# PSUM banks handed out from per-phase rings of single-slot tags, and the second-group projection pair computed one output tile at a time

A Trainium2 kernel in Tile, reviewed for correctness before it was run.

## The reference

~~~python
import jax, jax.numpy as jnp
from jax import lax
import numpy as np
D_MODEL = 2048
BATCH = 1
SEQ = 1024
DEPTH = 1
DEC_BATCH = 1
DEC_SEQ = 256
PAST_LEN = 128
GRID_W = 64
NA_HEADS = 8
NA_HEAD_DIM = 128
NA_WIDTH = NA_HEADS * NA_HEAD_DIM
NA_WIN_ROWS = 8
NA_WIN_COLS = 16
ML_HEADS = 4
ML_HEAD_DIM = 256
ML_WIDTH = ML_HEADS * ML_HEAD_DIM
ML_CHUNK = 64
ML_CONV_W = 5
MIX_WIDTH = NA_WIDTH + ML_WIDTH
N_GATE_COLS = 2 * 2 * ML_HEADS
PROJ_COLS = 4 * NA_WIDTH + 5 * ML_WIDTH + N_GATE_COLS
RMS_EPS = 1e-6
kernel_name = 'hymba_na2d_mlstm_bidir_encoder'
def rmsnorm(x, w):
    xf = x.astype(jnp.float32)
    y = xf * lax.rsqrt(jnp.mean(xf * xf, axis=-1, keepdims=True) + RMS_EPS)
    return (y * w.astype(jnp.float32)).astype(x.dtype)
def window_start(i, win, n):
    return jnp.clip(i - win // 2, 0, n - win)
def neighbourhood_attention(q, k, v, rpb):
    B, T, H, Dh = q.shape
    rows = T // GRID_W
    wr = min(NA_WIN_ROWS, rows)
    wc = NA_WIN_COLS
    qg = q.reshape(B, rows, GRID_W, H, Dh)
    kg = k.reshape(B, rows, GRID_W, H, Dh)
    vg = v.reshape(B, rows, GRID_W, H, Dh)
    cols = jnp.arange(GRID_W)
    col_idx = window_start(cols, wc, GRID_W)[:, None] + jnp.arange(wc)[None, :]
    col_off = col_idx - cols[:, None] + (NA_WIN_COLS - 1)
    rpb_cols = rpb[:, :, col_off]
    scale = Dh ** -0.5
    def row_block(r):
        rs = window_start(r, wr, rows)
        kb = lax.dynamic_slice_in_dim(kg, rs, wr, axis=1)
        vb = lax.dynamic_slice_in_dim(vg, rs, wr, axis=1)
        kw = kb[:, :, col_idx]
        vw = vb[:, :, col_idx]
        qr = lax.dynamic_index_in_dim(qg, r, axis=1, keepdims=False)
        row_off = rs + jnp.arange(wr) - r + (NA_WIN_ROWS - 1)
        bias = jnp.take(rpb_cols, row_off, axis=1)
        s = jnp.einsum('bchd,bicjhd->bhcij', qr, kw, preferred_element_type=jnp.float32) * scale
        s = s + jnp.transpose(bias, (0, 2, 1, 3))[None].astype(jnp.float32)
        p = jax.nn.softmax(s.reshape(B, H, GRID_W, wr * wc), axis=-1).reshape(s.shape).astype(v.dtype)
        return jnp.einsum('bhcij,bicjhd->bchd', p, vw)
    out = lax.map(row_block, jnp.arange(rows))
    return jnp.transpose(out, (1, 0, 2, 3, 4)).reshape(B, T, H * Dh)
def mlstm_one_direction(q, k, v, log_i, log_f):
    B, T, H, D = q.shape
    L = ML_CHUNK
    NC = T // L
    qc = q.reshape(B, NC, L, H, D)
    kc = k.reshape(B, NC, L, H, D)
    vc = v.reshape(B, NC, L, H, D)
    ic = log_i.reshape(B, NC, L, H)
    fc = log_f.reshape(B, NC, L, H)
    b = jnp.cumsum(fc, axis=2)
    g = b[:, :, -1]
    a = g[:, :, None] - b + ic
    m_loc = jnp.max(a, axis=2)
    kw = kc * jnp.exp(a - m_loc[:, :, None])[..., None]
    kv_chunk = jnp.einsum('bnlhd,bnlhe->bnhde', kw, vc)
    k_chunk = jnp.sum(kw, axis=2)
    def step(carry, inp):
        C, n, m = carry
        g_c, m_c, kv_c, k_c = inp
        m_new = jnp.maximum(g_c + m, m_c)
        s_old = jnp.exp(g_c + m - m_new)
        s_cur = jnp.exp(m_c - m_new)
        C_new = s_old[..., None, None] * C + s_cur[..., None, None] * kv_c
        n_new = s_old[..., None] * n + s_cur[..., None] * k_c
        return (C_new, n_new, m_new), (C, n, m)
    init = (jnp.zeros((B, H, D, D), q.dtype), jnp.zeros((B, H, D), q.dtype), jnp.zeros((B, H), q.dtype))
    xs = (jnp.moveaxis(g, 1, 0), jnp.moveaxis(m_loc, 1, 0), jnp.moveaxis(kv_chunk, 1, 0), jnp.moveaxis(k_chunk, 1, 0))
    _, (C_prev, n_prev, m_prev) = lax.scan(step, init, xs)
    C_prev = jnp.moveaxis(C_prev, 0, 1)
    n_prev = jnp.moveaxis(n_prev, 0, 1)
    m_prev = jnp.moveaxis(m_prev, 0, 1)
    bh = jnp.swapaxes(b, 2, 3)
    ih = jnp.swapaxes(ic, 2, 3)
    lower = jnp.tril(jnp.ones((L, L), dtype=bool))
    d_log = jnp.where(lower, bh[..., :, None] - bh[..., None, :] + ih[..., None, :], -jnp.inf)
    inter = bh + m_prev[..., None]
    m_row = jnp.maximum(inter, jnp.max(d_log, axis=-1))
    p = jnp.exp(d_log - m_row[..., None]) * jnp.einsum('bnlhd,bnshd->bnhls', qc, kc)
    e_inter = jnp.exp(inter - m_row)
    num = e_inter[..., None] * jnp.einsum('bnlhd,bnhde->bnhle', qc, C_prev) + jnp.einsum('bnhls,bnshe->bnhle', p, vc)
    den = e_inter * jnp.einsum('bnlhd,bnhd->bnhl', qc, n_prev) + jnp.sum(p, axis=-1)
    h = num / jnp.maximum(jnp.abs(den), jnp.exp(-m_row))[..., None]
    return jnp.swapaxes(h, 2, 3).reshape(B, T, H, D)
def bidirectional_mlstm(q, k, v, gates):
    log_i = gates[:, :, :, 0]
    log_f = jax.nn.log_sigmoid(gates[:, :, :, 1])
    h_fwd = mlstm_one_direction(q, k, v, log_i[:, :, 0], log_f[:, :, 0])
    rev = lambda t: jnp.flip(t, axis=1)
    h_bwd = rev(mlstm_one_direction(rev(q), rev(k), rev(v), rev(log_i[:, :, 1]), rev(log_f[:, :, 1])))
    return h_fwd + h_bwd
def centred_depthwise_conv(x, w, b):
    C = x.shape[-1]
    pad = ML_CONV_W // 2
    y = lax.conv_general_dilated(x, w[:, None, :].astype(x.dtype), window_strides=(1,), padding=[(pad, pad)],
                                 dimension_numbers=('NWC', 'WIO', 'NWC'), feature_group_count=C)
    return y + b.astype(x.dtype)
def hybrid_layer(x, norm_w, w_in, na_rpb, conv_w, conv_b, gate_b, head_norm_w, w_out):
    B, T, _ = x.shape
    f32 = jnp.float32
    hn = rmsnorm(x, norm_w)
    proj = jnp.einsum('btd,dp->btp', hn, w_in)
    cuts = [int(c) for c in np.cumsum([NA_WIDTH] * 4 + [2 * ML_WIDTH, ML_WIDTH, ML_WIDTH, ML_WIDTH])]
    na_q, na_k, na_v, na_g, ml_qk, ml_v, ml_o, ml_z, ml_gp = jnp.split(proj, cuts, axis=-1)
    att = neighbourhood_attention(na_q.reshape(B, T, NA_HEADS, NA_HEAD_DIM), na_k.reshape(B, T, NA_HEADS, NA_HEAD_DIM),
                                  na_v.reshape(B, T, NA_HEADS, NA_HEAD_DIM), na_rpb)
    att = (att * jax.nn.silu(na_g)).astype(x.dtype)
    qk = jax.nn.silu(centred_depthwise_conv(ml_qk, conv_w, conv_b))
    mq, mk = jnp.split(qk, 2, axis=-1)
    mq = mq.reshape(B, T, ML_HEADS, ML_HEAD_DIM).astype(f32)
    mk = mk.reshape(B, T, ML_HEADS, ML_HEAD_DIM).astype(f32) * (ML_HEAD_DIM ** -0.5)
    mv = ml_v.reshape(B, T, ML_HEADS, ML_HEAD_DIM).astype(f32)
    gates = ml_gp.astype(f32).reshape(B, T, 2, 2, ML_HEADS) + gate_b.astype(f32)
    h = bidirectional_mlstm(mq, mk, mv, gates)
    h = rmsnorm(h, head_norm_w.reshape(ML_HEADS, ML_HEAD_DIM)).reshape(B, T, ML_WIDTH)
    mem = (h * jax.nn.sigmoid(ml_o.astype(f32)) * jax.nn.silu(ml_z.astype(f32))).astype(x.dtype)
    mixed = jnp.concatenate([att, mem], axis=-1)
    return x + jnp.einsum('btm,md->btd', mixed, w_out)
def setup_inputs(seed: int = 0) -> dict:
    key = jax.random.key(seed)
    ks = jax.random.split(key, 12)
    nrm = jax.random.normal
    x_prompt = nrm(ks[0], (BATCH, SEQ, D_MODEL), jnp.float32)
    x_sample = nrm(ks[1], (DEC_BATCH, DEC_SEQ, D_MODEL), jnp.float32)
    ln_w = 1.0 + 0.02 * nrm(ks[2], (DEPTH, D_MODEL), jnp.float32)
    w_in = nrm(ks[3], (DEPTH, D_MODEL, PROJ_COLS), jnp.float32) * (D_MODEL ** -0.5)
    na_rpb = 0.1 * nrm(ks[4], (DEPTH, NA_HEADS, 2 * NA_WIN_ROWS - 1, 2 * NA_WIN_COLS - 1), jnp.float32)
    ml_conv_w = nrm(ks[5], (DEPTH, ML_CONV_W, 2 * ML_WIDTH), jnp.float32) * (ML_CONV_W ** -0.5)
    ml_conv_b = 0.02 * nrm(ks[6], (DEPTH, 2 * ML_WIDTH), jnp.float32)
    ig_b = 0.1 * nrm(ks[7], (DEPTH, 2, 1, ML_HEADS), jnp.float32)
    fg_b = jnp.linspace(3.0, 6.0, ML_HEADS, dtype=jnp.float32)[None, None, None, :] + 0.1 * nrm(ks[8], (DEPTH, 2, 1, ML_HEADS), jnp.float32)
    ml_gate_b = jnp.concatenate([ig_b, fg_b], axis=2)
    ml_norm_w = 1.0 + 0.02 * nrm(ks[9], (DEPTH, ML_WIDTH), jnp.float32)
    w_out = nrm(ks[10], (DEPTH, MIX_WIDTH, D_MODEL), jnp.float32) * (MIX_WIDTH ** -0.5)
    final_norm_w = 1.0 + 0.02 * nrm(ks[11], (D_MODEL,), jnp.float32)
    return {'x_prompt': x_prompt, 'x_sample': x_sample, 'ln_w': ln_w, 'w_in': w_in, 'na_rpb': na_rpb,
            'ml_conv_w': ml_conv_w, 'ml_conv_b': ml_conv_b, 'ml_gate_b': ml_gate_b, 'ml_norm_w': ml_norm_w,
            'w_out': w_out, 'final_norm_w': final_norm_w}
def reference(x_prompt, x_sample, ln_w, w_in, na_rpb, ml_conv_w, ml_conv_b, ml_gate_b, ml_norm_w, w_out, final_norm_w):
    def trunk(x):
        for l in range(DEPTH):
            x = hybrid_layer(x, ln_w[l], w_in[l], na_rpb[l], ml_conv_w[l], ml_conv_b[l], ml_gate_b[l], ml_norm_w[l], w_out[l])
        return rmsnorm(x, final_norm_w)
    y_prompt = trunk(x_prompt)
    y_sample = trunk(x_sample)
    return (y_prompt, y_sample)
_drawn_inputs = setup_inputs
def setup_inputs(seed=0):
    import zlib
    import numpy as np
    out = dict(_drawn_inputs(seed))
    spreads = {}
    factors = {'ln_w': 6.038, 'na_rpb': 7.48, 'ml_conv_b': 8.0, 'ml_norm_w': 8.0, 'final_norm_w': 2.903}
    for name, (base, spread) in spreads.items():
        noise = np.random.default_rng([zlib.crc32(name.encode()), seed]).standard_normal(out[name].shape)
        drawn = base * np.exp(spread * noise) if base else spread * noise
        out[name] = __import__('jax').numpy.asarray(drawn.astype(out[name].dtype))
    for name, factor in factors.items():
        out[name] = (out[name] * factor).astype(out[name].dtype)
    return out
~~~

## The kernel before

This version passed the check below.

Parts that the change does not touch are left out, as marked.

~~~python
from contextlib import ExitStack
import concourse.bass as bass
import concourse.tile as tile
from concourse import mybir
from concourse.masks import make_identity
from concourse._compat import with_exitstack
F32 = mybir.dt.float32
F32R = mybir.dt.float32r
AF = mybir.ActivationFunctionType
ALU = mybir.AluOpType
P = 128
D = 2048
KT = D // P
TS = 256
TP = 1024
TT = TS + TP
GA, GB = 768, 512
GSZ, GOF = (GA, GB), (0, GA)
NA_H, ML_H = 8, 4
EPS = 1e-6
NEG = -1.0e30
NCH = 56
HALF = GA // 2
NU = 8
VW, VP = 258, 272
NRA, NWS, NWT, NPC, NPO = 3, 8, 4, 5, 6
NAK = 384
NV = 3
KC0 = (0, 8, 24, 32)
BKIND = (0, 1, 1, 2)
BIAS_S = 6 * NAK
LAG = 2
XFIRST = (0, 1, 8, 9, 2, 3, 10, 11, 4, 5)
QT0, KT0, GT0, QK0, OT0, ZT0 = 0, 8, 16, 24, 40, 48
SECOND = (
    GT0, QK0 + 8, GT0 + 2, QK0, KT0, GT0 + 4, KT0 + 2, GT0 + 6, KT0 + 4,
)
LATE = (0, 2, 4, 6)
SUMS = (6, 5, 7, 3)
@with_exitstack
def kernel_body(
    ctx: ExitStack,
    tc: tile.TileContext,
    xT: bass.AP,
    xtok: bass.AP,
    w_in: bass.AP,
    w_g: bass.AP,
    w_o: bass.AP,
    lnw: bass.AP,
    rpb_tab: bass.AP,
    conv_w: bass.AP,
    conv_b: bass.AP,
    gate_b: bass.AP,
    mlnw: bass.AP,
    fnw: bass.AP,
    y: bass.AP,
):
    nc = tc.nc
    V, S, G, PE, DM = nc.vector, nc.scalar, nc.gpsimd, nc.tensor, nc.sync
    const = ctx.enter_context(tc.tile_pool(name="const", bufs=1))
    dram = ctx.enter_context(tc.tile_pool(name="spill", bufs=1, space=bass.MemoryType.DRAM))
    ps = ctx.enter_context(tc.tile_pool(name="ps", bufs=3, space=bass.MemoryType.PSUM))
    def f(ap):
        return ap.bitcast(F32)
    def bank(tag, name):
        return ps.tile([P, 512], F32, tag=tag, name=name, bufs=3 if tag == "pr" else 5)
    pT = {n: dram.tile([P, TT], F32, tag=f"pT{n}", name=f"pT{n}") for n in range(GT0, NCH)}
    qS = [dram.tile([P, 2, TT], F32, tag=f"qS{h}", name=f"qS{h}") for h in range(NA_H)]
    kS = [dram.tile([P, 2, TT], F32, tag=f"kS{h}", name=f"kS{h}") for h in range(NA_H)]
    vS = {u: dram.tile([TT, 512], F32, tag=f"vS{u}", name=f"vS{u}") for u in range(NU)}
    cS = [dram.tile([P, 2, 2, TT], F32, tag=f"cS{i}", name=f"cS{i}") for i in range(2 * ML_H)]
    mixT = [dram.tile([P, TT], F32, tag=f"mx{k}", name=f"mx{k}") for k in range(KT)]
    aD = {
        s: dram.tile([ML_H, T // 256, 2, 256], F32, tag=f"aD{s}", name=f"aD{s}")
        for s, T in (("s", TS), ("p", TP))
    }
    cD = {n: dram.tile([P, TT], F32, tag=f"cD{n}", name=f"cD{n}") for n in range(8, 16)}
    qb = [dram.tile([P, 4], F32, tag=f"qb{n}", name=f"qb{n}") for n in range(16)]
    sD = {
        (n, i): dram.tile([P, 1024], F32, tag=f"sD{n}_{i}", name=f"sD{n}_{i}")
        for n in SECOND for i in SUMS
    }
    ident = const.tile([P, P], F32, tag="ident", name="ident")
    make_identity(nc, ident)
    ones = const.tile([P, P], F32, tag="ones", name="ones")
    G.memset(ones, 1.0)
    def tri(t, cm, base, fill_true):
# ... lines 88 to 93 left out
    mhalf = const.tile([P, 16], F32, tag="mhalf", name="mhalf")
    G.memset(mhalf, -0.5)
    lnw_sb = const.tile([P, KT], F32, tag="lnw", name="lnw_sb")
    DM.dma_start(lnw_sb, lnw)
    gt = const.tile([P, TT // P, 16], F32, tag="gt", name="gt")
    rcs = [const.tile([P, 6], F32, tag=f"rstdc{g}", name=f"rstdc{g}") for g in range(2)]
    ssq = [const.tile([P, 6, 2], F32, tag=f"ssq{g}", name=f"ssq{g}") for g in range(2)]
# ... lines 101 to 103 left out
    def x_raw(pool, shape, tag, bufs, g, k):
        raw = pool.tile([P, shape], F32, tag=tag, name=f"xr{g}_{k}", bufs=bufs)[:, : GSZ[g]]
        DM.dma_start(raw, xT[:, k, GOF[g] : GOF[g] + GSZ[g]])
        return raw
    def x_square(g, i):
        t, q = divmod(i, 2)
        r0 = GOF[g] + t * P
        raw = wa.tile([P, 1024], F32, tag="ra", name=f"xq{g}_{i}", bufs=NRA)
# ... lines 112 to 118 left out
    def x_stats(g, dgs):
        rc, rb = rcs[g], rbs[g]
        n = GSZ[g] // P // 2
        for c in range(2):
            b = bank("a", f"rsps{g}_{c}")
            dg = dgs(c)
            for t in range(n):
# ... lines 126 to 128 left out
                )
            PE.matmul(b[:, : n * P], ones, dg[:, : n * P], start=True, stop=True)
            V.tensor_copy(rb[:, c * n * P : (c + 1) * n * P], b[:, : n * P])
    def x_pair(k, name):
        pool = xp0 if k in XFIRST else xp1
        return [pool.tile([P, GB], F32R, tag=f"x{z}{k}", name=f"{name}{z}") for z in "hl"]
# ... lines 135 to 159 left out
    def store_q(n, tiles, parts):
        for c0, w, row in parts:
            for z, t in enumerate(tiles):
                if row is None:
                    DM.dma_start(qS[n][:, z, TP:], t[:, c0 : c0 + w])
# ... lines 165 to 171 left out
    def store_qk(n, C, new, parts):
# ... lines 173 to 185 left out
        t0 = 0 if w == GA else GA
        for z, t in enumerate((f(hi), lo)):
            DM.dma_start(kS[n - KT0][:, z, t0 : t0 + w], t[:, :w])
    PARTS_A = ((0, 512, 0), (512, 256, 8))
    PARTS_B = ((0, 256, 12), (256, 256, None))
# ... lines 191 to 205 left out
    def store_conv(ct, cv, hi, lo, spans):
        h, a = divmod(ct % 8, 2)
        n = max(b_ for _, b_, _ in spans)
        split(hi[:, :n], lo[:, :n], cv[:, :n], 0.5 if ct < 8 else 0.5 / 16.0)
        for a_, b_, t0 in spans:
            for z, t in enumerate((f(hi), lo)):
                DM.dma_start(cS[ct // 8 * ML_H + h][:, z, a, t0 : t0 + b_ - a_], t[:, a_:b_])
            if ct >= 8:
                DM.dma_start(cD[ct][:, t0 : t0 + b_ - a_], cv[:, a_:b_])
    def out_scaled(o, src, rb, n):
        if n < KT0:
            V.scalar_tensor_tensor(o, src, float(P) ** -0.5, rb, op0=ALU.mult, op1=ALU.mult)
# ... lines 218 to 220 left out
    xr = r_ctx.enter_context(tc.tile_pool(name="xr", bufs=1, side="right"))
    xa = a_ctx.enter_context(tc.tile_pool(name="xa", bufs=1))
    wa = a_ctx.enter_context(tc.tile_pool(name="wa", bufs=2))
    xb11, xg = {}, {}
    for kk in range(8):
        xpool = xr if kk < 4 else xa
        xb11[kk] = xpool.tile([P, 2, HALF], F32R, tag=f"xb{kk}", name=f"xb{kk}")
        for g_ in range(3):
            xg[g_, kk] = xpool.tile([P, 2, 2, HALF], F32R, tag=f"xg{g_}_{kk}", name=f"xg{g_}_{kk}")
    rbs = [xa.tile([P, GA], F32, tag="rstdb0", name="rstdb0"), None]
    XSLOT = {2: (0, 0), 3: (0, 1), 6: (1, 0), 5: (1, 1), 4: (2, 0), 7: (2, 1)}
    def xop(i, kk, b_):
# ... lines 233 to 235 left out
        return xg[g_, kk][:, b_, c]
    def mm_c(o, w, x, first, last):
        for m, (a_, b_) in enumerate(((0, 0), (0, 1), (1, 0))):
            PE.matmul(o, w(a_), x(b_), start=first and m == 0, stop=last and m == 2)
    def pc(name):
        return wa.tile([P, GA], F32, tag="pc", name=name, bufs=NPC)
    def wsa(name):
        return wa.tile([P, 2, 256], F32R, tag="wsa", name=name, bufs=NWS)
    def first_tiles():
        names = ("pr", "pr", "pr", "a", "a", "a", "a", "a")
        pb = [bank(t, f"fb{j}")[:, :HALF] for j, t in enumerate(names)]
        raw = {}
        def ops(g_, kk):
            if (g_, kk) not in xg:
                xg[g_, kk] = xa.tile([P, 2, 2, HALF], F32R, tag=f"xg{g_}_{kk}", name=f"xg{g_}_{kk}")
# ... lines 251 to 253 left out
        def load(kk, h):
            if kk == 7:
                r = pc(f"xr{kk}_{h}")
            elif h == 0:
                tag = f"xg2_{kk + 4}" if kk < 4 else f"xg1_{kk + 1}"
                t = xa.tile([P, 2, GA], F32, tag=tag, name=f"xr{kk}")
# ... lines 260 to 280 left out
        for kk in range(8):
            wr = wa.tile([P, 1024], F32, tag="ra", name=f"fr{kk}", bufs=NRA)
# ... lines 283 to 301 left out
            t12 = wa.tile([P, 2, HALF], F32R, tag="pc", name=f"fx{kk}", bufs=NPC)
# ... lines 303 to 374 left out
    def finish_a(n1, Cn):
        nm = f"A{n1}"
        for j in range(2):
            if n1 >= NCH:
                break
            if QK0 <= n1 < OT0:
                ct = n1 - QK0 + j
                DM.dma_start(qb[ct], Cn[j][:, GA - 4 :])
                cv = pc(f"{nm}cv{j}")
                yield from conv_taps(cv, Cn[j], ct, GA - 2, 2)
                hi = wa.tile([P, GA], F32R, tag="pc", name=f"{nm}ch{j}", bufs=NPC)
                store_conv(ct, cv, hi, Cn[j], ((0, GA - 2, 0),))
            else:
                if n1 < GT0:
                    store_qk(
                        n1 + j, Cn[j],
                        lambda dt: wa.tile([P, GA], dt, tag="pc", name=f"{nm}s{j}_{dt}", bufs=NPC),
# ... lines 392 to 397 left out
                elif n1 >= GT0:
                    th = pc(f"{nm}th{j}")
                    S.activation(th, Cn[j], AF.Tanh, scale=0.5)
                    V.scalar_tensor_tensor(Cn[j], th, 1.0, Cn[j], op0=ALU.add, op1=ALU.mult)
                DM.dma_start(pT[n1 + j][:, 0:GA], Cn[j])
            yield
        if n1 >= NCH:
# ... lines 405 to 407 left out
            for tt in range(GA // P):
                b = bank("a", f"{nm}v{tt}")
                for j in range(2):
                    PE.transpose(b[:, j * P : (j + 1) * P], Cn[j][:, tt * P : (tt + 1) * P], ident)
                vo = wa.tile([P, 2, 256], F32R, tag="vo", name=f"{nm}vo{tt}", bufs=1)
                store_v((n1 - NCH) // 2, tt * P, vo, b[:, :256])
                yield
    def pair_a(n1, bg=iter(()), hook=None):
        nm = f"A{n1}"
        tags = ("pr", "pr", "pr", "a", "a", "a", "a")
        order = (1, 5, 6, 4, 7, 2, 3)
        bk = {i: bank(t, f"{nm}b{i}")[:, :HALF] for i, t in zip(order, tags)}
        Cn, C = [], []
        def scaled(q):
            out_scaled(C[q], C[q], rbs[0][:, (q % 2) * HALF : (q % 2 + 1) * HALF], n1)
        def plus(q, src, i):
            V.tensor_tensor(C[q], C[src], bk[i], op=ALU.add)
# ... lines 425 to 442 left out
        for r in range(4):
            if r == 2 and hook is not None:
                hook()
            if r == 3:
                Cn += [pc(f"{nm}c{j}") for j in range(2)]
                C += [Cn[q // 2][:, (q % 2) * HALF : (q % 2 + 1) * HALF] for q in range(4)]
            raw = wa.tile([P, 1024], F32, tag="ra", name=f"{nm}r{r}", bufs=NRA)
            DM.dma_start(raw, w_in[n1 // 2, r])
            A = {(j, f_): raw[:, (2 * j + f_) * 256 :][:, :256] for j in range(2) for f_ in range(2)}
            def summed(i, x, y_, op):
                t = wa.tile([P, 256], F32, tag="wt", name=f"{nm}t{r}{i}", bufs=NWT)
# ... lines 454 to 456 left out
            for i in order:
# ... lines 458 to 463 left out
                elif i == 3:
                    src[3] = summed(3, A[0, 1], src[6], ALU.subtract)
                if n1 in SECOND and i in SUMS:
                    DM.dma_start(sD[n1, i][:, r * 256 : (r + 1) * 256], src[i])
                t = wsa(f"{nm}s{r}{i}")
# ... lines 469 to 482 left out
    def gates_a():
        raw = wa.tile([P, 1024], F32, tag="ra", name="gAw", bufs=NRA)
# ... lines 485 to 489 left out
        st = []
        for i, src in enumerate((*ab, *ext)):
            t = wsa(f"gAt{i}").rearrange("p h c -> p (h c)")[:, : 8 * 32 + 96]
            G.memset(f(t), 0.0)
            tv = t[:, :256].rearrange("p (k h c) -> p k h c", h=2, c=16)
            sv = src.rearrange("p (k c) -> p k c", c=16)
            split_a(tv[:, :, 0, :], tv[:, :, 1, :], sv)
            st.append(t)
        sel = raw[0:32, 512:528]
        V.tensor_tensor(sel, ident[0:32, 0:16], ident[0:32, 16:32], op=ALU.add)
        gs = pc("gAg")
        for th, prods in enumerate((((0, 1), (1, 2)), ((2, 3), (3, 7)))):
            b = bank("a", f"gAb{th}")[:, :HALF]
            n = 0
            for w_, i in prods:
                for kk in range(8):
                    for hl_ in range(2):
                        PE.matmul(
                            b, st[w_][:, kk * 32 : kk * 32 + P], xop(i, kk, hl_),
                            start=n == 0, stop=n == 31,
# ... lines 510 to 512 left out
        for tt in range(GA // P):
            b = bank("a", f"gAt{tt}")
            PE.matmul(b[:, :16], gs[0:32, tt * P : (tt + 1) * P], sel, start=True, stop=True)
            V.scalar_tensor_tensor(
                gt[:, tt, :], b[:, :16], rcs[0][:, tt : tt + 1], gb_sb, op0=ALU.mult, op1=ALU.add
# ... lines 518 to 520 left out
    cw_sb = const.tile([P, 16, 5], F32, tag="cw", name="cw_sb")
    DM.dma_start(cw_sb, conv_w)
    cb_sb = const.tile([P, 16], F32, tag="cb", name="cb_sb")
    DM.dma_start(cb_sb, conv_b)
    gb_sb = const.tile([P, 16], F32, tag="gb", name="gb_sb")
    DM.dma_start(gb_sb, gate_b.partition_broadcast(P))
    w4_sb = const.tile([P, 8], F32, tag="w4", name="w4_sb")
# ... lines 528 to 534 left out
    def second_pools():
        r_ctx.close()
        for name, bufs in (("wb", 2), ("xp0", 1)):
            pools.append(ctx.enter_context(tc.tile_pool(name=name, bufs=bufs, side="right")))
    bg = opening
    for i, n1 in enumerate(order):
        bg = pair_a(n1, bg, second_pools if i == len(order) - 1 else None)
        if i == 1:
# ... lines 543 to 552 left out
    late = ctx.enter_context(tc.tile_pool(name="late", bufs=1))
    mask_f, mask_b = (
        tri(late.tile([P, P], F32, tag=n, name=n), cm, 0, (0.0, NEG))
        for n, cm in (("mask_f", -1), ("mask_b", 1))
    )
    xp1 = ctx.enter_context(tc.tile_pool(name="xp1", bufs=1))
    def po(name):
        return wb.tile([P, 520], F32, tag="po", name=name, bufs=NPO)
    def w_piece(src, name):
        raw = wb.tile([P, 1024], F32, tag="wraw", name=f"wr_{name}", bufs=2)
        dst = raw
        if len(src.shape) == 3:
            dst = raw.rearrange("p (j c) -> p j c", j=2)
        DM.dma_start(dst, src)
        return raw
    def w_split(raw, lo_, hi_, name):
        n = hi_ - lo_
        t = wb.tile([P, 2, 544], F32R, tag="wsp", name=f"ws_{name}", bufs=4)
        split(t[:, 0, :n], t[:, 1, :n], raw[:, lo_:hi_])
        return t
    def conv_b(o, ct):
        cv = po(f"pcv{ct}")
        yield from conv_taps(cv, o, ct, 516, 0)
        hi = wb.tile([P, 520], F32R, tag="po", name=f"pch{ct}", bufs=NPO)
        store_conv(ct, cv, hi, o, ((0, 258, GA - 2), (260, 516, TP)))
    FORTH = ((0, 1), (0, 0), (1, 0))
    def proj_pair(n1, X, late=False):
        pb = [bank("pr", f"pc{n1}_{j}") for j in range(2)]
        for r in range(4):
            raw = w_piece(w_in[n1 // 2, r], f"{n1}_{r}")
            t = [w_split(raw, j * 512, j * 512 + 512, f"{n1}_{r}{j}") for j in range(2)]
            for f_ in range(2):
                for q in range(2):
                    xs = X.get(8 * f_ + 2 * r + q)
                    c = (2 * f_ + q) * P
                    first, last = r + f_ + q == 0, r == 3 and f_ == 1 and q == 1
                    for j, passes in enumerate((FORTH, FORTH[::-1])):
                        for m, (wi, xi) in enumerate(passes):
                            PE.matmul(
                                pb[j], t[j][:, wi, c : c + P], xs[xi],
                                start=first and m == 0, stop=last and m == 2,
                            )
        out = []
        for j in range(2):
            o = po(f"pco{n1}_{j}")
            if QK0 <= n1 < OT0:
                ct = n1 - QK0 + j
                DM.dma_start(o[:, 0:4], qb[ct])
                for z in (260, 518):
                    G.memset(o[:, z : z + 2], 0.0)
                out_scaled(
                    o[:, 4:].rearrange("p (s c) -> p s c", s=2)[:, :, :256],
                    pb[j].rearrange("p (s c) -> p s c", s=2),
                    rbs[1].rearrange("p (s c) -> p s c", s=2), n1,
                )
                for _ in conv_b(o, ct):
                    pass
                continue
            o = o[:, :GB]
            out_scaled(o, pb[j], rbs[1], n1)
            if n1 < GT0:
                store_qk(
                    n1 + j, o,
                    lambda dt: wb.tile([P, 520], dt, tag="po", name=f"ps{n1}_{j}_{dt}", bufs=NPO),
                    PARTS_B,
                )
            elif not late:
                DM.dma_start(pT[n1 + j][:, GA:], o)
            out.append(o)
        return out
    def late_gate(ch, X):
        os_ = proj_pair(OT0 + ch, X, True)
        for o_ in os_:
            S.activation(o_, o_, AF.Tanh, scale=0.5)
        for j, z_ in enumerate(proj_pair(ZT0 + ch, X, True)):
            k = 8 + ch + j
            th = po(f"lt{k}")[:, :GB]
            S.activation(th, z_, AF.Tanh, scale=0.5)
            V.scalar_tensor_tensor(z_, th, 1.0, z_, op0=ALU.add, op1=ALU.mult)
            V.scalar_tensor_tensor(z_, os_[j], 1.0, z_, op0=ALU.add, op1=ALU.mult)
            DM.dma_start(th, mixT[k][:, GA:])
            V.scalar_tensor_tensor(z_, th, w4_sb[:, k - 8 : k - 7], z_, op0=ALU.mult, op1=ALU.mult)
            DM.dma_start(mixT[k][:, GA:], z_)
    def proj_v(u, X):
# ... lines 637 to 639 left out
        if gates:
            outs = [bank("a", f"pv{u}_{i}")[:, :w] for i in range(nt)]
        else:
            pb = [bank("pr", f"pv{u}_{i}") for i in range(nt // 2)]
            outs = [pb[t // 2][:, (t % 2) * 256 : (t % 2) * 256 + 256] for t in range(nt)]
        for r in range(4):
            raw = w_piece(w_in[NCH // 2 + u, r], f"v{u}_{r}")
            rawv = raw.rearrange("p (j f q c) -> p f q j c", j=2, f=2, q=2)
            if gates:
                graw = wb.tile([P, 2, 2, 16], F32, tag="wgr", name=f"wg{r}", bufs=2)
# ... lines 650 to 652 left out
            for f_ in range(2):
                t = wb.tile([P, 2, 544], F32R, tag="wsp", name=f"wsv_{u}_{r}_{f_}", bufs=4)
# ... lines 655 to 657 left out
                )
                split(h2, l2, rawv[:, f_])
                if gates:
                    split(t4[:, 0, :, 256:272], t4[:, 1, :, 256:272], graw[:, f_])
                for tt in range(nt):
                    for q in range(2):
                        first, last = r + f_ + q == 0, r == 3 and f_ == 1 and q == 1
                        xh, xl = X.get(8 * f_ + 2 * r + q)
                        for m, (xs, wi) in enumerate(((xh, 0), (xh, 1), (xl, 0))):
                            PE.matmul(
                                outs[tt],
                                xs[:, tt * P : (tt + 1) * P],
                                t[:, wi, q * w : (q + 1) * w],
                                start=first and m == 0 and (gates or tt % 2 == 0),
                                stop=last and m == 2 and (gates or tt % 2 == 1),
                            )
        rc = rcs[1]
        for tt in range(nt):
            o = wb.tile([P, 520], F32R, tag="po", name=f"vo{u}_{tt}", bufs=NPO)
# ... lines 677 to 683 left out
    def hf(name):
        return ap.tile([P, 4 * VP], F32R, tag="hf", name=name, bufs=8)
    def mid(name, n=512, dt=F32):
        return ap.tile([P, 512], dt, tag="mid", name=name, bufs=6)[:, :n]
    def sml(name, n=256, dt=F32):
        return ap.tile([P, 260], dt, tag="sml", name=name, bufs=6)[:, :n]
    def na_tile(tag, shape, name, bufs, dt=F32):
        return ap.tile(shape, dt, tag=tag, name=name, bufs=bufs)
    def na_softmax(nm, qs, ks, nkeys, h, boff):
        b = bank("a", f"{nm}s")
        for i, (a_, b_) in enumerate(((0, 0), (0, 1), (1, 0))):
            PE.matmul(b[:, :nkeys], qs(a_), ks(b_), start=i == 0, stop=i == 2)
        bt = na_tile("nbt", [P, NAK], f"{nm}bt", 2)[:, :nkeys]
        DM.dma_start(bt, rpb_tab[h, :, boff : boff + nkeys])
# ... lines 698 to 706 left out
    def na_transpose(nm, st, order, dst):
        b = bank("a", f"{nm}t")
        n = len(order)
        for i, c in enumerate(order):
            PE.transpose(b[:, i * P : (i + 1) * P], st[:, c * P : (c + 1) * P], ident)
        bv = b[:, : n * P].rearrange("p (k q) -> p k q", q=P)
        S.copy(dst[0], bv)
        V.tensor_tensor(dst[1], bv, f(dst[0]), op=ALU.subtract)
    def na_sample(h):
        nm = f"nas{h}"
        qk = na_tile("nqk", [P, 4, TP], f"{nm}qk", 1, F32R)[:, :, :TS]
        for i, src in enumerate((qS[h], kS[h])):
            DM.dma_start(f(qk[:, 2 * i : 2 * i + 2]), src[:, :, TP:])
        yield
# ... lines 721 to 742 left out
        yield
        b = bank("a", f"{nm}o")
        for c in range(2):
            for i, (a_, b_) in enumerate(((0, 0), (0, 1), (1, 0))):
                PE.matmul(
                    b[:, :TS], v[:, c, a_], pt[:, b_, c * TS : (c + 1) * TS],
                    start=c == 0 and i == 0, stop=c == 1 and i == 2,
                )
        o = na_tile("nst", [P, NAK], f"{nm}ot", 3)[:, :TS]
# ... lines 752 to 755 left out
    def na_prompt(h):
# ... lines 757 to 767 left out
        def block(c4):
# ... lines 769 to 797 left out
            yield
            b = bank("a", f"{n2}o")
            b2 = b.rearrange("p (z c) -> p z c", z=2)
            ends = ((0, 0), (P, 3))
            for o, m in ends:
                PE.matmul(
                    b2[:, :, o : o + P], v[:, m, 0],
                    pt[:, :, 512 + o : 512 + o + P], start=m == 0, stop=False,
# ... lines 806 to 808 left out
            S.copy(osum, b[:, 256:])
            for j, m in enumerate((1, 2)):
                for a_, b_ in ((0, 0), (0, 1), (1, 0)):
                    PE.matmul(
                        b[:, :256], v[:, m, a_],
                        pt[:, b_, j * 256 : (j + 1) * 256], start=False, stop=False,
# ... lines 815 to 835 left out
    def ml_tris():
        t = xs2.tile([P, 512], F32, tag="gm", name="tris", bufs=2)
# ... lines 838 to 841 left out
    def ml_gates(sq, tris):
        nt, t0 = (2, 8) if sq == "s" else (8, 0)
        T = nt * P
# ... lines 845 to 847 left out
        def sm(name):
            return late.tile([P, nt, 8], F32, tag=f"{nm}{name}", name=f"{nm}{name}")
        bd, bo, em = (sm(n) for n in ("bd", "bo", "em"))
        tmp = xs2.tile([P, 512], F32, tag="gm", name=f"{nm}tmp", bufs=2)
# ... lines 852 to 875 left out
        rfi, rma = (
            [xs2.tile([8, TP], F32, tag="gr", name=f"{nm}r{w_}{i}", bufs=4) for i in range(2)]
# ... lines 878 to 920 left out
        F, B = slice(0, 4), slice(4, 8)
        ei, w = (sm(n) for n in ("ei", "w"))
        so = late.tile([P, nt // 2, 8], F32, tag=f"{nm}so", name=f"{nm}so")
# ... lines 924 to 963 left out
    def ml_units(sq, h, gates):
# ... lines 965 to 982 left out
        def load_v(name, J, dst):
# ... lines 984 to 995 left out
            return vt
        def mm3(o, lhs, rhs, first, last):
            for m, (a_, b_) in enumerate(((0, 0), (0, 1), (1, 0))):
                PE.matmul(o, lhs(a_), rhs(b_), start=first and m == 0, stop=last and m == 2)
        def kvt(name, tag="kvf", bufs=4):
            t = ap.tile([P, 516], F32, tag=tag, name=name, bufs=bufs)
# ... lines 1002 to 1053 left out
        def out_unit(J):
# ... lines 1055 to 1109 left out
            for d in range(2):
                hc = d * 4 + h
                inter = J != (0, nc_ - 1)[d]
                for e in range(2):
                    if inter:
                        C = Cf if d == 0 else Cr
# ... lines 1116 to 1136 left out
            r = ap.tile([P, 8], F32, tag="smr", name=f"{n2}r", bufs=4)
# ... lines 1138 to 1158 left out
            yield
            tp = bank("a", f"{n2}tp")
            for e in range(2):
                V.tensor_scalar(hs[:, e, :], hs[:, e, :], r[:, 6 + e : 7 + e], None, op0=ALU.mult)
                for et in range(2):
                    PE.transpose(
                        tp[:, et * 256 + e * P : et * 256 + (e + 1) * P],
                        hs[:, e, et * P : (et + 1) * P], ident,
# ... lines 1167 to 1190 left out
    class LazyX:
        def __init__(self):
            self.t = {}
        def get(self, k):
            if k not in self.t:
                self.t[k] = x_split(x_raw(wb, 520, "po", NPO, 1, k), k, 1)
            return self.t[k]
    def run(*streams):
        active = [[] for _ in streams]
        streams = [list(u) for u in streams]
        with tc.high_priority():
            while any(streams) or any(active):
                for todo, act in zip(streams, active):
                    if todo:
                        act.append(todo.pop(0))
                    for u_ in reversed(list(act)):
                        if next(u_, "end") == "end":
                            act.remove(u_)
    X = LazyX()
    rbs[1] = late.tile([P, GB], F32, tag="rstdb1", name="rstdb1")
    s_ctx, att_ctx = ExitStack(), ExitStack()
    xs2 = s_ctx.enter_context(tc.tile_pool(name="xs2", bufs=1))
    sums = {}
    def operand_sums():
        for kk in range(8):
            raw = xs2.tile([P, 2, 512], F32, tag="raw2", name=f"xq2_{kk}", bufs=3)
# ... lines 1217 to 1224 left out
            for h in range(2):
                t = xs2.tile([P, 2, 512], F32R, tag=f"s{h}{kk}", name=f"xs{h}_{kk}")
# ... lines 1227 to 1230 left out
    BLOCK = {1: 0, 2: 1, 4: 3}
    def pair_s(n1, tag, bg):
        nm = f"S{n1}"
        bx, by, bz = (bank(tag, f"{nm}b{i}") for i in "xyz")
        x0, y0, z0, y1, z1 = bx[:, :256], by[:, :256], bz[:, :256], by[:, 256:], bz[:, 256:]
        conv = QK0 <= n1 < OT0
        off = (4, 262) if conv else (0, 256)
        Cn = [xs2.tile([P, 520], F32, tag="sc", name=f"{nm}c0", bufs=2), po(f"{nm}c1")]
# ... lines 1239 to 1243 left out
        for s_, (i, bk, first) in enumerate(steps):
            pool, tag_, n = ((xs2, "raw2", 3), (wb, "wraw", 2))[s_ % 2]
            raw = pool.tile([P, 1024], F32, tag=tag_, name=f"{nm}r{i}", bufs=n)
            if i in BLOCK:
                DM.dma_start(
                    raw.rearrange("p (r c) -> p r c", r=4),
                    w_in[n1 // 2].rearrange("r p c -> p r c")[
                        :, :, BLOCK[i] * 256 : (BLOCK[i] + 1) * 256
                    ],
# ... lines 1253 to 1255 left out
            for q in range(2):
                pool = (wb, xs2)[q]
                t = pool.tile([P, 2, 544], F32R, tag="wsp", name=f"{nm}s{i}{q}", bufs=(4, 3)[q])
                split(t[:, 0, :512], t[:, 1, :512], raw[:, q * 512 : (q + 1) * 512])
                for k in range(4):
                    kk = 4 * q + k
                    if i in XS2:
                        f_, c = XS2[i]
                        xs = [z[:, c * 256 : (c + 1) * 256] for z in X.get(kk + f_)]
                    else:
                        g_, c = XS3[i]
                        xs = [sums[g_, kk][:, z, c * 256 : (c + 1) * 256] for z in range(2)]
                    for m, (wi, xi) in enumerate(FORTH):
                        PE.matmul(
                            bk, t[:, wi, k * P : (k + 1) * P], xs[xi],
                            start=first and kk == 0 and m == 0, stop=kk == 7 and m == 2,
                            skip_group_check=True,
                        )
# ... lines 1274 to 1292 left out
        for _ in bg:
            pass
        rb = [rbs[1][:, c * 256 : (c + 1) * 256] for c in range(2)]
        for o, c in zip(Cn, ((c0, c1), (c2, c3))):
            if conv:
                out_scaled(c[0], c[0], rb[0], n1)
                out_scaled(c[1], c[1], rb[1], n1)
            else:
                out_scaled(o[:, :GB], o[:, :GB], rbs[1], n1)
        return finish_s(n1, Cn)
    def finish_s(n1, Cn):
        for j, o in enumerate(Cn):
# ... lines 1305 to 1312 left out
            if n1 < GT0:
                store_qk(
                    n1 + j, o,
                    lambda dt: wb.tile([P, 520], dt, tag="po", name=f"S{n1}_{j}_{dt}", bufs=NPO),
# ... lines 1317 to 1320 left out
            if OT0 <= n1 < ZT0:
                S.activation(o, o, AF.Tanh, scale=0.5)
            elif n1 >= GT0:
                th = po(f"S{n1}th{j}")[:, :GB]
                S.activation(th, o, AF.Tanh, scale=0.5)
                V.scalar_tensor_tensor(o, th, 1.0, o, op0=ALU.add, op1=ALU.mult)
            DM.dma_start(pT[n1 + j][:, GA:], o)
            yield
    proj_v(4, X)
    x_stats(1, lambda c: po(f"xdg1_{c}")[:, :256])
    with tc.high_priority():
        tris = ml_tris()
        gates = {sq: ml_gates(sq, tris) for sq in ("p", "s")}
    proj_v(0, X)
    proj_pair(QT0, X)
    operand_sums()
    bg = iter(())
    for i, n in enumerate(SECOND):
        bg = pair_s(n, ("pr", "a")[i % 2], bg)
    for _ in bg:
        pass
    s_ctx.close()
    ap = att_ctx.enter_context(tc.tile_pool(name="att", bufs=2))
    for i in range(ML_H):
        for u in (("v", 4 + i), QK0 + 8 + 2 * i, QK0 + 2 * i, ("v", i), QT0 + 2 * i, KT0 + 2 * i):
            if isinstance(u, tuple):
                if i:
                    proj_v(u[1], X)
            elif u not in SECOND and u != QT0:
                proj_pair(u, X)
    def paced(units, n):
        units = list(units)
        m = len(units)
        at = {(j * n) // m: u for j, u in enumerate(units)}
        return [at.get(j, iter(())) for j in range(n)]
    na = [[u for h in (2 * i, 2 * i + 1) for u in (na_sample(h), *na_prompt(h))] for i in range(ML_H)]
    run(
        [
            u for i in range(ML_H)
            for u in paced((u for sq in ("s", "p") for u in ml_units(sq, i, gates[sq])), len(na[i]))
        ],
        [u for us in na for u in us],
    )
    for ch in LATE:
        late_gate(ch, X)
    att_ctx.close()
    mp = ctx.enter_context(tc.tile_pool(name="mp", bufs=1))
    TH, NT = TT // 2, TT // P // 2
    yD = [dram.tile([P, 1024], F32, tag=f"yD{t}", name=f"yD{t}") for t in range(TT // P)]
    XTAGS = [(xp0 if k in XFIRST else xp1, f"x{z}{k}") for k in range(KT) for z in "hl"]
    def xslot(i, name, dt=F32):
        pool, tag = XTAGS[i]
        return pool.tile([P, GB], dt, tag=tag, name=name)
    def mix_block(kh, th, kk):
        t = mp.tile([P, TH], F32, tag=f"mb{kh}{th}{kk}", name=f"mb{kh}{th}{kk}")
        G.dma_start(t, mixT[8 * kh + kk][:, th * TH : (th + 1) * TH])
        return t
    Ad = [mix_block(1, 0, kk) for kk in range(8)]
    Ae = [mix_block(0, 1, kk) for kk in range(8)]
    Ac = [mix_block(1, 1, kk) for kk in range(8)]
    Aa = [mix_block(0, 0, kk) for kk in range(8)]
    fnb = [xslot(28 + i, f"fnb{i}") for i in range(4)]
    T2 = {}
    Y = {}
    ss = [mp.tile([P, 4], F32, tag=f"oss{t}", name=f"oss{t}") for t in range(2 * NT)]
    pair_of = {}
    def w_block(kh, nb, kk, name):
        raw = po(f"wb_{name}")[:, :512]
        DM.dma_start(raw, w_o[nb, :, (8 * kh + kk) * 512 : (8 * kh + kk + 1) * 512])
        return raw
    def w_pure(kh, nb, kk, name):
        k = 8 * kh + kk
        if kk % 2 == 0:
            src = w_o[nb, :, k * 512 : (k + 2) * 512]
            pair_of["n"] = pair_of.get("n", -1) + 1
            if pair_of["n"] % 3 == 2:
                pair_of["w"] = mp.tile([P, 1024], F32, tag="wr2", name=f"wp_{name}")
                DM.dma_start(pair_of["w"], src)
            else:
                pair_of["w"] = w_piece(src, f"wp_{name}")
        return pair_of["w"][:, (kk % 2) * 512 : (kk % 2 + 1) * 512]
    def m_sum(x, y_, op, name):
        t = mp.tile([P, TH], F32, tag="ms", name=name, bufs=2)
# ... lines 1404 to 1439 left out
    def y_init(p, q):
        th, nh = divmod(q, 2)
        for tt in range(NT):
            y_ = Y[p, q, tt] = xslot(q * NT + tt, f"y{p}_{q}_{tt}")
# ... lines 1444 to 1446 left out
    def y_done(p, q, tt):
        th, nh = divmod(q, 2)
        t, c = th * NT + tt, 2 * p + nh
        jk = mp.tile([P, 512], F32, tag="jk", name=f"jk{p}_{q}_{tt}", bufs=1)
# ... lines 1451 to 1455 left out
    def finish(th, tt):
# ... lines 1457 to 1461 left out
        else:
            yr = mp.tile([P, 2 * TH], F32, tag="mo", name=f"yr{t}", bufs=4)[:, :1024]
            DM.dma_start(yr, yD[t])
            y1 = [yr[:, :512], yr[:, 512:]]
        rs = mp.tile([P, 1], F32, tag="rs", name=f"rs{t}", bufs=4)
# ... lines 1467 to 1477 left out
    HOLD = 2
    def product(p, i, bk, first, each):
        held = []
        tail = (p, i) == (1, 2)
        def mms(tt, kk, m, w, last):
            for j, (wi, xi) in enumerate(((1, 0), (0, 0), (0, 1))[:: 1 if tt % 2 else -1]):
                PE.matmul(
                    bk[tt], m[xi][:, tt * P : (tt + 1) * P], w[wi],
                    start=first and kk == 0 and j == 0, stop=last and j == 2,
                    skip_group_check=True,
                )
        for kk in range(8):
            nm = f"{p}_{i}_{kk}"
            ms, wsrc = operands(p, i, kk)
            if tail:
                m = [
                    mp.tile([P, TH], F32R, tag=f"mb{z}{z}{kk}", name=f"mo{nm}_{z}") for z in range(2)
                ]
            else:
                t = mp.tile([P, 2, TH], F32R, tag="mo", name=f"mo{nm}", bufs=4)
                m = [t[:, z] for z in range(2)]
            split(*m, ms)
            if tail and kk >= 4:
                w = [xslot(2 * kk + 12 + z, f"wt{nm}_{z}", F32R) for z in range(2)]
            else:
                t = wb.tile([P, 2, 544], F32R, tag="wsp", name=f"wo_{nm}", bufs=4)
                w = [t[:, z, :512] for z in range(2)]
            split(*w, wsrc)
            if tail or kk >= 8 - HOLD:
                held.append((kk, m, w))
                continue
            for tt in range(NT):
# ... lines 1510 to 1515 left out
    def p_banks(p, j):
        return [bank("pr" if next(slots) == "p" else "a", f"po{p}_{j}_{i}") for i in range(NT)]
    for i in range(4):
        DM.dma_start(fnb[i], fnw[i * 512 : (i + 1) * 512].partition_broadcast(P))
    SUB = ALU.subtract
    for p in range(2):
        def reads(bk, *adds, done=None, fin=None):
            def each(tt):
                for q, op in adds:
                    y_add(p, q, tt, bk[tt], op)
                if done is not None:
                    y_done(p, done, tt)
                if fin is not None and p == 1:
                    finish(fin, tt)
            return each
# ... lines 1531 to 1555 left out
def _layout(inputs):
# ... lines 1557 to 1559 left out
    xT = np.ascontiguousarray(x.reshape(TT, KT, P).transpose(2, 1, 0))
    w = g["w_in"][0]
    cols = {}
    o = 0
# ... lines 1564 to 1613 left out
def kernel(**inputs):
# ... lines 1615 to 1623 left out
    for name, a in _layout(inputs).items():
        arrays[f"in_{name}_dram"] = a
        args.append(
            nc.dram_tensor(f"in_{name}_dram", a.shape, _mybir.dt.from_np(a.dtype), kind="ExternalInput").ap()
        )
    args.append(nc.dram_tensor("out_0_dram", (TT, D), F32, kind="ExternalOutput").ap())
# ... lines 1630 to 1635 left out
~~~

## The change

The attention phase is short of PSUM banks while the projections hold two at once. The change names each of the eight banks with its own one-slot tag and deals them from two rings. The split can then move from 3+5 to 2+6 for attention and back to 3+5 for the output projection. `proj_pair` now finishes output tile j=0 before j=1, so it needs one bank at a time. Its weights are loaded as two half-width row groups per DMA.

~~~diff
--- before.py
+++ after.py
@@ -61,10 +61,13 @@
     dram = ctx.enter_context(tc.tile_pool(name="spill", bufs=1, space=bass.MemoryType.DRAM))
     ps = ctx.enter_context(tc.tile_pool(name="ps", bufs=3, space=bass.MemoryType.PSUM))
     def f(ap):
         return ap.bitcast(F32)
+    rings = {"pr": [0, 1, 2], "a": [3, 4, 5, 6, 7]}
     def bank(tag, name):
-        return ps.tile([P, 512], F32, tag=tag, name=name, bufs=3 if tag == "pr" else 5)
+        i = rings[tag].pop(0)
+        rings[tag].append(i)
+        return ps.tile([P, 512], F32, tag=f"k{i}", name=name, bufs=1)
     pT = {n: dram.tile([P, TT], F32, tag=f"pT{n}", name=f"pT{n}") for n in range(GT0, NCH)}
     qS = [dram.tile([P, 2, TT], F32, tag=f"qS{h}", name=f"qS{h}") for h in range(NA_H)]
     kS = [dram.tile([P, 2, TT], F32, tag=f"kS{h}", name=f"kS{h}") for h in range(NA_H)]
     vS = {u: dram.tile([TT, 512], F32, tag=f"vS{u}", name=f"vS{u}") for u in range(NU)}
@@ -576,41 +579,45 @@
         hi = wb.tile([P, 520], F32R, tag="po", name=f"pch{ct}", bufs=NPO)
         store_conv(ct, cv, hi, o, ((0, 258, GA - 2), (260, 516, TP)))
     FORTH = ((0, 1), (0, 0), (1, 0))
     def proj_pair(n1, X, late=False):
-        pb = [bank("pr", f"pc{n1}_{j}") for j in range(2)]
-        for r in range(4):
-            raw = w_piece(w_in[n1 // 2, r], f"{n1}_{r}")
-            t = [w_split(raw, j * 512, j * 512 + 512, f"{n1}_{r}{j}") for j in range(2)]
-            for f_ in range(2):
-                for q in range(2):
-                    xs = X.get(8 * f_ + 2 * r + q)
-                    c = (2 * f_ + q) * P
-                    first, last = r + f_ + q == 0, r == 3 and f_ == 1 and q == 1
-                    for j, passes in enumerate((FORTH, FORTH[::-1])):
-                        for m, (wi, xi) in enumerate(passes):
-                            PE.matmul(
-                                pb[j], t[j][:, wi, c : c + P], xs[xi],
-                                start=first and m == 0, stop=last and m == 2,
-                            )
         out = []
         for j in range(2):
+            pb = bank("pr", f"pc{n1}_{j}")
+            for r in range(4):
+                if r % 2 == 0:
+                    raw = w_piece(
+                        w_in[n1 // 2, r : r + 2, :, j * 512 : (j + 1) * 512].rearrange(
+                            "r p c -> p r c"
+                        ),
+                        f"{n1}_{j}{r}",
+                    )
+                t = w_split(raw, r % 2 * 512, r % 2 * 512 + 512, f"{n1}_{j}{r}")
+                for fq in range(4):
+                    f_, q = divmod(fq, 2)
+                    xs = X.get(8 * f_ + 2 * r + q)
+                    first, last = r + fq == 0, r + fq == 6
+                    for m, (wi, xi) in enumerate(FORTH[:: (1, -1)[fq % 2]]):
+                        PE.matmul(
+                            pb, t[:, wi, fq * P : fq * P + P], xs[xi],
+                            start=first and m == 0, stop=last and m == 2,
+                        )
             o = po(f"pco{n1}_{j}")
             if QK0 <= n1 < OT0:
                 ct = n1 - QK0 + j
                 DM.dma_start(o[:, 0:4], qb[ct])
                 for z in (260, 518):
                     G.memset(o[:, z : z + 2], 0.0)
                 out_scaled(
                     o[:, 4:].rearrange("p (s c) -> p s c", s=2)[:, :, :256],
-                    pb[j].rearrange("p (s c) -> p s c", s=2),
+                    pb.rearrange("p (s c) -> p s c", s=2),
                     rbs[1].rearrange("p (s c) -> p s c", s=2), n1,
                 )
                 for _ in conv_b(o, ct):
                     pass
                 continue
             o = o[:, :GB]
-            out_scaled(o, pb[j], rbs[1], n1)
+            out_scaled(o, pb, rbs[1], n1)
             if n1 < GT0:
                 store_qk(
                     n1 + j, o,
                     lambda dt: wb.tile([P, 520], dt, tag="po", name=f"ps{n1}_{j}_{dt}", bufs=NPO),
@@ -1338,8 +1345,9 @@
     for i, n in enumerate(SECOND):
         bg = pair_s(n, ("pr", "a")[i % 2], bg)
     for _ in bg:
         pass
+    rings.update({"pr": [0, 1], "a": [2, 3, 4, 5, 6, 7]})
     s_ctx.close()
     ap = att_ctx.enter_context(tc.tile_pool(name="att", bufs=2))
     for i in range(ML_H):
         for u in (("v", 4 + i), QK0 + 8 + 2 * i, QK0 + 2 * i, ("v", i), QT0 + 2 * i, KT0 + 2 * i):
@@ -1363,8 +1371,9 @@
     )
     for ch in LATE:
         late_gate(ch, X)
     att_ctx.close()
+    rings.update({"pr": [0, 1, 2], "a": [3, 4, 5, 6, 7]})
     mp = ctx.enter_context(tc.tile_pool(name="mp", bufs=1))
     TH, NT = TT // 2, TT // P // 2
     yD = [dram.tile([P, 1024], F32, tag=f"yD{t}", name=f"yD{t}") for t in range(TT // P)]
     XTAGS = [(xp0 if k in XFIRST else xp1, f"x{z}{k}") for k in range(KT) for z in "hl"]
~~~

## The check

The check is the build for the chip, then a run in the instruction-level simulator with its race detector on. The run must end, and the outputs must be finite and agree with the reference within bounds. The ways it can end:

A. it passes
B. a data race: two accesses to the same memory (SBUF, PSUM or DRAM) that nothing orders, a PSUM bank conflict among them
C. a semaphore race: a wait that different increments can meet, or an increment or clear that is not ordered with a wait and can change what the wait sees
D. deadlock or hang: instructions wait on each other for ever, whether the build finds the cycle, the simulator stops, or the run times out
E. NaN or inf turns up in an output or on the way
F. wrong values: finite, but they differ from the reference by more than the check allows
G. a read of memory that was never written or still holds another tile's data, or an access out of bounds
H. the build refuses the kernel: no space, an operand or instruction that the hardware rules do not allow, or a check of the builder such as low-precision accumulation
I. the chip stops the program with an error

## The review, before the run

**proj_pair arithmetic.** The source `w_in[n1 // 2, r : r + 2, :, j * 512 : (j + 1) * 512]`, rearranged to `p r c`, is [128, 2, 512]. It fits the existing 3-D branch of `w_piece`. `w_split(raw, r % 2 * 512, ...)` selects row group r, and `fq * P` equals the old `(2 * f_ + q) * P`. The x index `8 * f_ + 2 * r + q` is unchanged.

`r + fq == 0` and `r + fq == 6` each hold once, at (0,0) and (3,3). The bank therefore gets one start and one stop over 48 matmuls. Reversing `FORTH` on odd `fq` only changes the order of the sum. Safe.

**SBUF slots in proj_pair.** `wraw` (2) and `wsp` (4) serve one piece at a time. `late_gate` holds two `os_`, two `z_` and one `th`, so five of six `po`. X is already loaded by `proj_v(4, X)`. Safe.

**Capacity and hazards.** Eight tags `k0..k7` with `bufs=1` and 2 KiB tiles fill PSUM exactly. Reuse of a bank, including bank 2 when it moves between rings, is ordered by the tile release on the same tag. No race or stale read follows.

**Attention phase.** `proj_v` takes `nt // 2` = 2 "pr" banks, and the ring [0, 1] gives two distinct ones. "a" has six. The visible na and ml steps appear to use their banks within one step. The middle of `out_unit` is not shown; four numerator banks allocated in a row fit a ring of six.

**Output phase.** `p_banks` takes NT = 5 banks per call, and these are read in tt order. Releases are first-in, first-out, so a ring behaves like the pool there.

**Slot semantics, the real change.** A five-slot tag let a new tile take whichever slot was free. Now `rings[tag].pop(0)` fixes the bank at the call, and the new tile must wait for that bank's previous owner, even if another bank is idle.

`pair_a` takes four "a" banks for products 4, 7, 2 and 3 and holds them from r=0 to the end of r=3. Under the old pool its background generator recycled the single fifth slot. Under the ring only the first background tile gets the spare bank; the next four land on live accumulators.

- **V finish:** transposes tt=0..5 get banks 7, 3, 4, 5, 6, 7 when the running pair holds 3, 4, 5, 6. tt=1..4 must wait for the evacuation by `plus`. That evacuation needs two `pc` slots. The previous pair holds two, so four of `NPC` = 5 are in use. This is slow but has no cycle.
- **Opening background:** `first_tiles` uses all five "a" banks, so the ring is back at 3. The first `pair_a` takes 3, 4, 5, 6. If `x_stats(0, ...)` runs in `opening`, `rsps0_0` gets 7 and `rsps0_1` gets 3, which is product 4's accumulator.
  - Bank 3 is released only after product 4 is added into C[2]. C[2] is built up from C[0] and C[1], so both new `Cn` tiles are needed, and with them two `pc` slots.
  - The eight opening banks make four 768-wide tiles. If these sit in `pc` awaiting `rbs[0]`, whose second half comes from `rsps0_1`, only one slot remains.
  - If a `pc` tile of the opening's tail is also written in code ahead of `Cn`, `Cn` queues behind it.
  - The cycle is `rsps0_1` → product 4 evacuation → `Cn` → opening tiles → `rbs[0]` → `rsps0_1`. The build would report it.

The place of `x_stats(0)` is not shown. `x_square` comes in twelve small chunks for this group, which suits a background generator, and `bg = opening` feeds the first `pair_a`. If the statistics come before product 4's first write, or if the opening tiles do not use `pc`, the cycle disappears.

**Least trust:** `bank` inside `pair_a` with its background.

Chances: A 40, B 2, C 1, D 49, E 1, F 3, G 1, H 3, I 0.

Forecast: D

## The result

The version deadlocked.

~~~text
DeadlockException: Deadlock detected!
Tile rsps0_1_1191 (needed by I-1195, InstMatmult from kernel.py::133) is waiting for a slot of tag 'k3' of pool 'ps' (bufs=1); all of that tag's slots are held by A4b4_969.
Tile gAw_1708 (needed by I-1728, InstTensorTensor from kernel.py::502) is waiting for a slot of tag 'ra' of pool 'wa' (bufs=3); all of that tag's slots are held by A6r1_1475, A6r2_1548, A6r3_1623.
Tile A6b1_1375 (needed by I-1387, InstMatmult from kernel.py::242) is waiting for a slot of tag 'k0' of pool 'ps' (bufs=1); all of that tag's slots are held by A4b1_966.
Tile A6b5_1376 (needed by I-1398, InstMatmult from kernel.py::242) is waiting for a slot of tag 'k1' of pool 'ps' (bufs=1); all of that tag's slots are held by A4b5_967.
Tile A6b6_1377 (needed by I-1419, InstMatmult from kernel.py::242) is waiting for a slot of tag 'k2' of pool 'ps' (bufs=1); all of that tag's slots are held by A4b6_968.
Tile A6b4_1378 (needed by I-1428, InstMatmult from kernel.py::242) is waiting for a slot of tag 'k4' of pool 'ps' (bufs=1); all of that tag's slots are held by A4b7_970.
Tile A6b7_1379 (needed by I-1449, InstMatmult from kernel.py::242) is waiting for a slot of tag 'k5' of pool 'ps' (bufs=1); all of that tag's slots are held by A4b2_971.
Tile A6b2_1380 (needed by I-1458, InstMatmult from kernel.py::242) is waiting for a slot of tag 'k6' of pool 'ps' (bufs=1); all of that tag's slots are held by A4b3_972.
Tile A6s16_1499 (needed by I-1500, InstTensorCopy from kernel.py::153) is waiting for a slot of tag 'wsa' of pool 'wa' (bufs=8); all of that tag's slots are held by A6s01_1384, A6s02_1455, A6s04_1425, A6s05_1395, A6s06_1416, A6s07_1446, A6s11_1477, A6s15_1488.
Tile A6t26_1570 (needed by I-1571, InstTensorTensor from kernel.py::457) is waiting for a slot of tag 'wt' of pool 'wa' (bufs=4); all of that tag's slots are held by A6t13_1537, A6t16_1497, A6t17_1517, A6t25_1559.
If the tiles on a line above must be live at the same time, raise bufs= for their tag or give some of them another tag.
  line 1639, in kernel: with _tile.TileContext(nc, schedule_with_timeline_sim=True) as tc:
~~~

## The repair

A later version passed the same check. Against the failing version:

~~~diff
--- before.py
+++ after.py
@@ -53,26 +53,31 @@
     gate_b: bass.AP,
     mlnw: bass.AP,
     fnw: bass.AP,
     y: bass.AP,
 ):
     nc = tc.nc
     V, S, G, PE, DM = nc.vector, nc.scalar, nc.gpsimd, nc.tensor, nc.sync
     const = ctx.enter_context(tc.tile_pool(name="const", bufs=1))
     dram = ctx.enter_context(tc.tile_pool(name="spill", bufs=1, space=bass.MemoryType.DRAM))
-    ps = ctx.enter_context(tc.tile_pool(name="ps", bufs=3, space=bass.MemoryType.PSUM))
     def f(ap):
         return ap.bitcast(F32)
-    rings = {"pr": [0, 1, 2], "a": [3, 4, 5, 6, 7]}
+    ps = {}
+    def banks(pr, a):
+        if ps:
+            ps.pop("ctx").close()
+        ps.update(n=ps.get("n", -1) + 1, ctx=ExitStack(), pr=pr, a=a)
+        pool = tc.tile_pool(name=f"ps{ps['n']}", bufs=1, space=bass.MemoryType.PSUM)
+        ps["pool"] = ps["ctx"].enter_context(pool)
     def bank(tag, name):
-        i = rings[tag].pop(0)
-        rings[tag].append(i)
-        return ps.tile([P, 512], F32, tag=f"k{i}", name=name, bufs=1)
+        return ps["pool"].tile([P, 512], F32, tag=tag, name=name, bufs=ps[tag])
+    banks(3, 5)
+    ctx.callback(lambda: ps["ctx"].close())
     pT = {n: dram.tile([P, TT], F32, tag=f"pT{n}", name=f"pT{n}") for n in range(GT0, NCH)}
     qS = [dram.tile([P, 2, TT], F32, tag=f"qS{h}", name=f"qS{h}") for h in range(NA_H)]
     kS = [dram.tile([P, 2, TT], F32, tag=f"kS{h}", name=f"kS{h}") for h in range(NA_H)]
     vS = {u: dram.tile([TT, 512], F32, tag=f"vS{u}", name=f"vS{u}") for u in range(NU)}
     cS = [dram.tile([P, 2, 2, TT], F32, tag=f"cS{i}", name=f"cS{i}") for i in range(2 * ML_H)]
     mixT = [dram.tile([P, TT], F32, tag=f"mx{k}", name=f"mx{k}") for k in range(KT)]
     aD = {
         s: dram.tile([ML_H, T // 256, 2, 256], F32, tag=f"aD{s}", name=f"aD{s}")
         for s, T in (("s", TS), ("p", TP))
@@ -1340,19 +1345,19 @@
         gates = {sq: ml_gates(sq, tris) for sq in ("p", "s")}
     proj_v(0, X)
     proj_pair(QT0, X)
     operand_sums()
     bg = iter(())
     for i, n in enumerate(SECOND):
         bg = pair_s(n, ("pr", "a")[i % 2], bg)
     for _ in bg:
         pass
-    rings.update({"pr": [0, 1], "a": [2, 3, 4, 5, 6, 7]})
+    banks(2, 6)
     s_ctx.close()
     ap = att_ctx.enter_context(tc.tile_pool(name="att", bufs=2))
     for i in range(ML_H):
         for u in (("v", 4 + i), QK0 + 8 + 2 * i, QK0 + 2 * i, ("v", i), QT0 + 2 * i, KT0 + 2 * i):
             if isinstance(u, tuple):
                 if i:
                     proj_v(u[1], X)
             elif u not in SECOND and u != QT0:
                 proj_pair(u, X)
@@ -1366,19 +1371,19 @@
         [
             u for i in range(ML_H)
             for u in paced((u for sq in ("s", "p") for u in ml_units(sq, i, gates[sq])), len(na[i]))
         ],
         [u for us in na for u in us],
     )
     for ch in LATE:
         late_gate(ch, X)
     att_ctx.close()
-    rings.update({"pr": [0, 1, 2], "a": [3, 4, 5, 6, 7]})
+    banks(3, 5)
     mp = ctx.enter_context(tc.tile_pool(name="mp", bufs=1))
     TH, NT = TT // 2, TT // P // 2
     yD = [dram.tile([P, 1024], F32, tag=f"yD{t}", name=f"yD{t}") for t in range(TT // P)]
     XTAGS = [(xp0 if k in XFIRST else xp1, f"x{z}{k}") for k in range(KT) for z in "hl"]
     def xslot(i, name, dt=F32):
         pool, tag = XTAGS[i]
         return pool.tile([P, GB], dt, tag=tag, name=name)
     def mix_block(kh, th, kk):
         t = mp.tile([P, TH], F32, tag=f"mb{kh}{th}{kk}", name=f"mb{kh}{th}{kk}")
~~~

## Why

**Fault.** In `bank`, `i = rings[tag].pop(0)` fixes the bank when the code asks for it. `tag=f"k{i}"` with `bufs=1` then makes the tile wait for that one bank, however many others are idle. Before the change, tag "a" had five interchangeable slots.

**Counting the ring.** `first_tiles` takes five "a" banks, so the ring stands at 3 again. A4 asks for products 4, 7, 2 and 3. The message shows them on k3 (A4b4), k4 (A4b7), k5 (A4b2) and k6 (A4b3). In `x_stats`, trip c=0 makes `rsps0_0`, which by the ring is k7. Trip c=1 makes `rsps0_1`, which wraps to k3. A6b4, A6b7 and A6b2 then fall on k4, k5 and k6, as the message confirms.

**Code order.** A4b4 (969) comes first, then `rsps0_1` (1191), then A6's banks (from 1375). The waiter `rsps0_1` needs k3, and the earlier A4b4 holds it.

**Why A4b4 stays.** A4's products are finished. All eight `wsa` slots belong to A6, and that tag is served in code order, so A4's weight tiles were all read and released. What is outstanding is the reading of its banks into `Cn`, which comes from tag `pc`.

`rsps0_1` feeds the second half of `rbs[0]` through `V.tensor_copy(rb[...], b[...])`. The opening tiles most likely need that half for their scaling. Their later `pc` tiles would then stand unwritten in front of A4's `Cn`. So the inferred cycle is: `rsps0_1` → A4b4's readers → A4's `Cn` → opening `pc` tiles → `rbs[0]` → `rsps0_1`.

A bank really had come free before A6 took it. A6s03 is missing from the held `wsa` list although the later A6s11 is on it, so it was written and released. Its matmuls into A6b3, which the ring puts on k7, had therefore run, and `rsps0_0` had given k7 up. With a shared tag, `rsps0_1` could have taken that slot.

The other lines are consequences. A6's banks wait for A4's banks. The `wsa`, `wt` and `ra` tags then fill with A6's tiles, and `gAw` waits behind `A6r1` to `A6r3`.

**Repair.** `bank` again uses `tag=tag` and `bufs=ps[tag]`, with `banks(3, 5)` at the start, so any free "a" slot serves. This cures the fault, because the wait for a particular bank is gone.

`banks(2, 6)` and the later `banks(3, 5)` carry the new split by closing one PSUM pool and opening another. They replace the two `rings.update` lines, which run after the place of the deadlock and did not cause it. The `ctx.callback` line only closes the last pool. The `proj_pair` rewrite is unchanged in the repaired version and has nothing to do with the fault.

**Not settled.** The evacuation order in `pair_a`, the opening's tail and the call of `x_stats(0, ...)` are among the lines left out. No `pc` tile is named in the message, so the link from `Cn` to `rbs[0]` is inferred. Whether the rings would also have locked in a later phase was not run.

## On a chip

The chip never sees this fault: the exception arises while the kernel is scheduled at build, so no program exists to load. It is a set of waits for slots that the scheduler could not resolve under its slot rules, and the debugging-hangs page of the Trainium skill gives unsatisfiable waits as a usual cause of kernel hangs. The first point rests on the tool message; how a program with such waits would behave on the chip was not run.

## The review in hindsight

The forecast was right. The deciding step was to separate a shared tag from a fixed bank ("the new tile must wait for that bank's previous owner, even if another bank is idle") and then to count the ring: "`rsps0_0` gets 7 and `rsps0_1` gets 3, which is product 4's accumulator". The message names exactly that pair on k3.

One part is not borne out. The review argued partly from exhausted `pc` slots: "only one slot remains". The message has no waiter on `pc`, which it would be expected to have if a ready `Cn` write lacked only a slot. The review's other reason fits better: `Cn` "queues behind" an earlier `pc` tile whose own write waits for data.

The remaining doubt, 40 for A, came from the place of `x_stats(0, ...)` and from whether the opening tiles use `pc`, both of which the lines left out would settle. The remark that the V finish "has no cycle" was not tested, since the build stopped earlier.

## What to carry to other kernels

When a tag with several slots is split into one-slot tags dealt in rotation, the slot count stays the same but a tile can no longer take whichever slot is free. Walk the rotation through every place where a long-lived holder shares the ring with short-lived background tiles, and see which holder the wrap lands on. Then ask whether that holder's release depends, through data or through the code order of another tag, on the tile now waiting. To change a split between phases, close the pool and open one with new slot counts, as the repair that passed does.
